# A change to a kernel

A Trainium2 kernel in Tile. Each change is traced through the code before it is run; then its result is given, and at the end why.

## The inputs

From the reference program:

~~~python
D_MODEL = 1024
BATCH = 1
SEQ = 512
DEPTH = 2
CTX_LEN = 256
GRID_W = 64
HEAD_DIM = 64
A_HEADS = 8
A_KV_HEADS = 2
A_WINDOW = 128
A_BLOCK = 128
B_HEADS = 8
NA_KH = 8
NA_KW = 16
NA_QCOLS = 16
NA_BAND = 32
C_HEADS = 4
C_DK = 128
C_DV = 128
D_HEADS = 4
D_DK = 64
D_DV = 128
D_GATE_RANK = 16
D_GATE_NORM = 16.0
CHUNK = 32
N_BRANCH = 4
D_FF = 4 * D_MODEL
ROPE_BASE = 10000.0
EPS = 1e-6
NEG_INF = -1e30
A_QW = A_HEADS * HEAD_DIM
A_KVW = A_KV_HEADS * HEAD_DIM
B_W = B_HEADS * HEAD_DIM
C_KW = C_HEADS * C_DK
C_VW = C_HEADS * C_DV
D_KW = D_HEADS * D_DK
D_VW = D_HEADS * D_DV
BRANCH_W = 512
IN_NAMES = ('a_q', 'a_k', 'a_v', 'b_q', 'b_k', 'b_v', 'c_q', 'c_f_fwd', 'c_f_bwd', 'c_i', 'c_g',
            'd_q', 'd_k', 'd_v', 'd_gk_fwd', 'd_gk_bwd', 'd_g', 'merge')
IN_SIZES = (A_QW, A_KVW, A_KVW, B_W, B_W, B_W, C_KW, C_KW, C_KW, C_VW, C_VW,
            D_KW, D_KW, D_VW, D_GATE_RANK, D_GATE_RANK, D_VW, N_BRANCH * D_MODEL)
IN_WIDTH = sum(IN_SIZES)
def setup_inputs(seed: int = 0) -> dict:
    key = jax.random.key(seed)
    ks = jax.random.split(key, 20)
    f32 = jnp.float32
    def nrm(k, shape, s):
        return jax.random.normal(k, shape, f32) * s
    return {
        'x': nrm(ks[0], (BATCH, SEQ, D_MODEL), 1.0),
        'c': nrm(ks[1], (BATCH, D_MODEL), 1.0),
        'ctx': nrm(ks[2], (BATCH, CTX_LEN, D_MODEL), 1.0),
        'c_ctx': nrm(ks[3], (D_MODEL,), 1.0),
        'w_mod': nrm(ks[4], (DEPTH, D_MODEL, 6 * D_MODEL), 0.5 * D_MODEL ** -0.5),
        'b_mod': nrm(ks[5], (DEPTH, 6 * D_MODEL), 0.02),
        'norm_gains': 1.0 + nrm(ks[6], (DEPTH, 4, D_MODEL), 0.1),
        'w_in': nrm(ks[7], (DEPTH, D_MODEL, IN_WIDTH), D_MODEL ** -0.5),
        'a_sink': nrm(ks[8], (DEPTH, A_HEADS), 0.5),
        'b_rel_bias': nrm(ks[9], (DEPTH, B_HEADS, 2 * NA_KH - 1, 2 * NA_KW - 1), 0.5),
        'c_lower_bounds': nrm(ks[10], (DEPTH, C_KW), 0.1),
        'c_norm': 1.0 + nrm(ks[11], (DEPTH, C_DV), 0.1),
        'd_gate_up': nrm(ks[12], (DEPTH, 2, D_GATE_RANK, D_KW), D_GATE_RANK ** -0.5),
        'd_gate_bias': nrm(ks[13], (DEPTH, 2, D_KW), 0.1),
        'd_norm': 1.0 + nrm(ks[14], (DEPTH, D_DV), 0.1),
        'w_branch': nrm(ks[15], (DEPTH, N_BRANCH, BRANCH_W, D_MODEL), BRANCH_W ** -0.5),
        'w_out': nrm(ks[16], (DEPTH, D_MODEL, D_MODEL), D_MODEL ** -0.5),
        'w_ff1': nrm(ks[17], (DEPTH, D_MODEL, D_FF), D_MODEL ** -0.5),
        'w_ff2': nrm(ks[18], (DEPTH, D_FF, D_MODEL), D_FF ** -0.5),
    }
def setup_inputs(seed=0):
    import zlib
    import numpy as np
    out = dict(_drawn_inputs(seed))
    spreads = {}
    factors = {'a_sink': 8.0, 'b_rel_bias': 4.307, 'c_lower_bounds': 8.0, 'd_gate_bias': 4.201}
    for name, (base, spread) in spreads.items():
        noise = np.random.default_rng([zlib.crc32(name.encode()), seed]).standard_normal(out[name].shape)
        drawn = base * np.exp(spread * noise) if base else spread * noise
        out[name] = __import__('jax').numpy.asarray(drawn.astype(out[name].dtype))
    for name, factor in factors.items():
        out[name] = (out[name] * factor).astype(out[name].dtype)
    return out
~~~

## The kernel

This version passes the check below. Parts that the changes do not touch are left out, as marked.

~~~python
from contextlib import ExitStack
import numpy as np
import concourse.bass as bass
import concourse.tile as tile
from concourse import mybir
F32 = mybir.dt.float32
F32R = mybir.dt.float32r
BF16 = mybir.dt.bfloat16
U8 = mybir.dt.uint8
AF = mybir.ActivationFunctionType
ALU = mybir.AluOpType
AX = mybir.AxisListType
D = 1024
NLAT = 512
NTOK = 768
DEPTH = 2
FF = 4096
EPS = 1e-6
# ... lines 19 to 23 left out
for _n, _s in _SIZES.items():
    _OFF[_n] = _o
    _o += _s
HALVES = ((0, 384), (384, 384))
LAT = ((0, 512),)
def run_all(gen):
    for _ in gen:
        pass
class Weights:
    NR, NH = 2, 4
    def __init__(self, b, wp, n):
        self.b, self.wp, self.n = b, wp, n
        self.specs = []
        self.pos = self.nsplit = self.ndma = self.freed = 0
        self.raw, self.parts = {}, {}
# ... lines 39 to 44 stand in the diff
        self.b.nc.sync.dma_start(t, self.wp[i])
        self.raw[i] = t
        self.ndma += 1
    def split(self):
        i = self.nsplit
        nc = self.b.nc
        while self.ndma <= i:
            self.dma()
        raw = self.raw.pop(i)
# ... lines 54 to 58 left out
        nc.scalar.activation(hi, raw, AF.Copy)
        self.credit += self.pool_share
        if self.credit >= 1.0:
            self.credit -= 1.0
            nc.gpsimd.tensor_tensor(lo, raw, hi.bitcast(F32), op=ALU.subtract)
        else:
# ... lines 65 to 74 stand in the diff
            self.extra = -1
            self.split()
            self.extra = 0
    def next(self, spec):
        i = self.pos
        self.specs.append(spec)
        self.pos += 1
        if self.nsplit <= i:
            self.split()
        self.fill()
        return self.parts.pop(i)
    def done(self, n=1):
        self.freed += n
class Builder:
    def __init__(self, tc, a, np_pieces):
# ... lines 90 to 92 left out
        self.side = []
        self.bank = 0
    def nm(self, s):
        self.uid += 1
        return f"{s}_{self.uid}"
    def u(self, name, dt=F32):
        return self.p.tile([128, 1536], dt, tag="u", name=self.nm(name))
    def v(self, name, dt=F32):
        return self.p.tile([128, 1024], dt, tag="v", name=self.nm(name))
    def small(self, shape, name, dt=F32):
        return self.sm.tile(shape, dt, tag="sm", name=self.nm(name))
    def t5(self, name):
        return self.p.tile([128, 512], F32, tag="t", name=self.nm(name))
    def psd(self, name="pd"):
        return self.pd.tile([128, 512], F32, tag="d", name=self.nm(name))
    def pss(self, name="ps"):
        return self.psS.tile([128, 1024], F32, tag="S", name=self.nm(name))
    def psq(self, name="pq"):
        return self.pq.tile([128, 512], F32, tag="q", name=self.nm(name))
    def step(self, n=1):
        for _ in range(n):
            while self.side:
                try:
                    next(self.side[0])
                    break
                except StopIteration:
                    self.side.pop(0)
    def drain(self, left=0):
        while len(self.side) > left:
            run_all(self.side.pop(0))
# ... lines 123 to 145 stand in the diff
        am = self.t5("amask")
# ... lines 147 to 154 stand in the diff
        c0, c1 = self.clb[:, 0, :], self.clb[:, 1, :]
        nc.vector.tensor_tensor(lb[:, 0], c0, c1, op=ALU.max)
        nc.vector.tensor_tensor(lb[:, 1], c0, lb[:, 0], op=ALU.subtract)
        nc.vector.tensor_tensor(lb[:, 2], c1, lb[:, 0], op=ALU.subtract)
        nc.scalar.activation(lb[:, 1:3], lb[:, 1:3], AF.Exp)
        nc.vector.tensor_tensor(lb[:, 0], lb[:, 1], lb[:, 2], op=ALU.add)
        nc.vector.reciprocal(lb[:, 0], lb[:, 0])
        nc.vector.tensor_tensor(lb[:, 1], lb[:, 1], lb[:, 0], op=ALU.mult)
        nc.vector.tensor_tensor(lb[:, 2], lb[:, 2], lb[:, 0], op=ALU.mult)
        nc.vector.tensor_tensor(lb[:, 3], lb[:, 1], lb[:, 2], op=ALU.add)
# ... lines 165 to 219 stand in the diff
                nc.tensor.matmul(ps[:, h * 512:(h + 1) * 512], self.ones, acc[w][:, h * 512:(h + 1) * 512],
                                 start=True, stop=True)
            t = self.v("gvec")
            nc.vector.tensor_tensor(t, ps, ng, op=ALU.mult)
# ... lines 224 to 285 stand in the diff
        nc = self.nc
        ss = self.small([128, 8], "ss")
        xn = self.u("xn")[:, :1024]
        nc.scalar.activation(xn, x, AF.Square, accum_out=ss[:, 0:1])
        r = self.rstd(ss[:, 0:1], 1, 1.0 / D)
        nc.vector.tensor_scalar(xn, x, r, None, op0=ALU.mult)
        yield
        ps = self.pss("xT")
        for k in range(8):
            nc.tensor.transpose(ps[:, k * 128:(k + 1) * 128], xn[:, k * 128:(k + 1) * 128], self.ident)
        h = xn
        for k in range(8):
            if k % 2:
                nc.scalar.activation(h[:, k * 128:(k + 1) * 128], ps[:, k * 128:(k + 1) * 128], AF.Identity,
                                     scale=sc[:, k:k + 1], bias=sh[:, k:k + 1])
            else:
                nc.vector.tensor_scalar(h[:, k * 128:(k + 1) * 128], ps[:, k * 128:(k + 1) * 128],
                                        sc[:, k:k + 1], sh[:, k:k + 1], op0=ALU.mult, op1=ALU.add)
        h3 = h.rearrange("p (k t) -> p k t", k=8)
        hi, lo = hT[0][:, :, t * 128:(t + 1) * 128], hT[1][:, :, t * 128:(t + 1) * 128]
# ... lines 306 to 309 left out
        return (self.hp.tile([128, 8, NTOK], F32R, tag="hh", name=self.nm("hTh")),
                self.hp.tile([128, 8, NTOK], F32R, tag="hl", name=self.nm("hTl")))
    def mm3(self, ps, whi, wlo, hhi, hlo, nk, M, t0, n, brk=True):
# ... lines 313 to 315 left out
        for w, h in ((whi, hlo), (wlo, hhi), (whi, hhi)):
            for k in range(nk):
                nc.tensor.matmul(ps[:M, :n], w(k)[:, :M], h(k, t0, n), start=(i == 0), stop=(i == tot - 1))
# ... lines 319 to 321 left out
    def proj(self, l, *items):
        W = self.W
        hh, hl = self.hT
        ws = {}
        for r in range(max(len(it[1]) for it in items)):
            for i, (cols, halves, evac, M) in enumerate(items):
                if r >= len(halves):
                    continue
                if r == 0:
                    ws[i] = [w.rearrange("p (k c) -> p k c", k=8) for w in W.next(("in", l, tuple(cols)))]
                hi3, lo3 = ws[i]
                t0, n = halves[r]
                ps = self.psd()
                yield from self.mm3(ps, lambda k: hi3[:, k], lambda k: lo3[:, k],
                                    lambda k, t, m: hh[:, k, t:t + m], lambda k, t, m: hl[:, k, t:t + m], 8, M, t0, n)
                evac(ps, t0, n)
# ... lines 338 to 343 stand in the diff
        return f
    def ev_silu(self, dst):
        def f(ps, t0, n):
            self.nc.scalar.activation(dst[:, t0:t0 + n], ps[:, :n], AF.Sigmoid)
            self.nc.vector.tensor_tensor(dst[:, t0:t0 + n], dst[:, t0:t0 + n], ps[:, :n], op=ALU.mult)
        return f
    def ev_perm(self, dst, scale=1.0):
        def f(ps, t0, n):
            nl = min(n, NLAT - t0)
            o = dst[:, :NLAT].rearrange("p (c r) -> p r c", r=8)[:, t0 // 64:(t0 + nl) // 64, :]
            self.nc.scalar.activation(o, ps[:, :nl].rearrange("p (r c) -> p r c", c=64), AF.Copy, scale=scale)
            if nl < n:
                self.nc.scalar.activation(dst[:, NLAT:NLAT + n - nl], ps[:, nl:n], AF.Copy, scale=scale)
# ... lines 357 to 361 left out
    def decay_ap(self, pt, pn, b, first, n):
        if first == "q":
            off, xs = 1, pn - 1
        else:
            off, xs = pn + 1, -(pn + 1)
        return bass.AP(pt.tensor, pt.offset + off, [pt.ap[0], (2, n), (xs, 2), (0, b)])
    def rec(self, l, R, ys):
# ... lines 369 to 387 left out
        for lev in range(8):
            b = 1 << (lev - 1) if lev else 0
            pss = []
# ... lines 391 to 406 left out
            if lev:
# ... lines 408 to 412 left out
                src = pt[:, :2 * pn].rearrange("p (x m e) -> p x m e", x=2, e=2)
# ... lines 414 to 429 left out
        for x in range(2):
            sq = seqs[x]
# ... lines 432 to 448 left out
        for hh, (r0, dk, zs) in enumerate(heads):
# ... lines 450 to 464 left out
            ss = self.small([128, 8], "oss")
# ... lines 466 to 469 left out
            nc.vector.tensor_tensor(on[:, :n].rearrange("p (k v) -> p k v", v=128), o3,
                                    r[:, :, None].to_broadcast([128, nout, 128]), op=ALU.mult)
            yield
            pt2 = self.pss("oT")
            for blk in range(nout):
                c = slice(blk * 128, (blk + 1) * 128)
                nc.tensor.transpose(pt2[:, c], on[:, c], self.ident)
            nc.vector.scalar_tensor_tensor(ys[hh][:, :n], pt2[:, :n], R["gain"], zs[:, NTOK:NTOK + n],
                                           op0=ALU.mult, op1=ALU.mult)
            yield
    def halves(self, l, ctx):
        return HALVES if (l == 0 or ctx) else LAT
    def cols(self, name, c0, n=128):
        o = _OFF[name] + c0
        return range(o, o + n)
    def d_gates(self, l, first):
        nc = self.nc
        z = self.u("zgk")
        gup = z[:, NTOK:NTOK + 256]
        nc.sync.dma_start(gup[:48], self.a["gup"][l])
# ... lines 490 to 496 stand in the diff
            for x in range(2):
                j = 1 - x
                for t0, n in HALVES:
                    ps = self.psd()
                    nc.tensor.matmul(ps[:, :n], gup[32 * j:32 * j + 16, p * 128:(p + 1) * 128],
                                     z[32 * j:32 * j + 16, t0:t0 + n], start=True, stop=True)
                    nc.scalar.activation(Fs[p][:, x * NTOK + t0:x * NTOK + t0 + n], ps[:, :n], AF.Identity,
                                         bias=self.gbias[:, l, j * 2 + p:j * 2 + p + 1])
                yield
        for p in range(2):
            nc.scalar.activation(tmp[p], Fs[p], AF.Abs)
        for p in range(2):
            nc.scalar.activation(tmp[p], tmp[p], AF.Exp, scale=-1.0)
        for p in range(2):
            nc.scalar.activation(tmp[p], tmp[p], AF.Ln, bias=1.0)
            nc.vector.scalar_tensor_tensor(Fs[p], Fs[p], 0.0, tmp[p], op0=ALU.min, op1=ALU.subtract)
        for p in range(2):
            nc.scalar.activation(Fs[p], Fs[p], AF.Exp, scale=1.0 / 16)
        self.dF = Fs
        yield
    def d_pair(self, l, p, ys):
# ... lines 518 to 521 left out
        def ev_k(ps, t0, n):
            nc.scalar.activation(KR[:, t0:t0 + n], ps[:, :n], AF.Copy)
            nc.vector.tensor_copy(KR[:, NTOK + t0:NTOK + t0 + n], KR[:, t0:t0 + n])
            nc.scalar.activation(ksum[:, t0:t0 + n], ps[:, :n], AF.Copy, scale=2.0)
        few = self.halves(l, False)
        if l:
            few = ((0, 256), (256, 256))
        items = [(self.cols("d_k", p * 128), HALVES, ev_k, 128),
                 (self.cols("d_q", p * 128), few, self.ev_copy(q, 0.125), 128)]
        for i in range(2):
            items.append((self.cols("d_v", (2 * p + i) * 128), HALVES, self.ev_copy(zs[i]), 128))
        if p == 0:
            yield from self.d_gates(l, items[:3])
        else:
            yield from self.proj(l, *items[:3])
        yield from self.proj(l, items[3])
        for i in range(2):
            yield from self.proj(l, (self.cols("d_g", (2 * p + i) * 128), self.halves(l, False),
                                     self.ev_silu(zs[i][:, NTOK:]), 128))
        R = dict(KR=KR, F=self.dF[p], q=q, ksum=ksum, heads=[(0, 64, zs[0]), (64, 64, zs[1])],
                 gain=self.gain[:, l * 2 + 1:l * 2 + 2])
        self.side.append(self.rec(l, R, ys))
    def c_head(self, l, h, ys):
        nc = self.nc
        KR, F, qk, zs = self.u("KR"), self.u("F"), self.u("qk"), self.u("zs")
        q, ksum = qk[:, :NTOK], qk[:, NTOK:]
        lb, om = self.lb[:, h:h + 1], self.omlb[:, h:h + 1]
        def ev_f(fx, kx):
            def f(ps, t0, n):
                fd = F[:, fx * NTOK + t0:fx * NTOK + t0 + n]
                kd = KR[:, kx * NTOK + t0:kx * NTOK + t0 + n]
                nc.scalar.activation(fd, ps[:, :n], AF.Sigmoid)
                nc.scalar.activation(kd, ps[:, :n], AF.Sigmoid, scale=-1.0)
                if l:
                    nc.vector.tensor_scalar(fd, fd, om, lb, op0=ALU.mult, op1=ALU.add)
                    nc.vector.tensor_scalar(kd, kd, om, None, op0=ALU.mult)
            return f
        yield from self.proj(l, (self.cols("c_ff", h * 128), HALVES, ev_f(1, 0), 128))
# ... lines 560 to 574 left out
    def a_proj(self, l, ys):
# ... lines 576 to 582 left out
        for i in range(4):
            cols = list(self.cols("a_q", i * 64, 64)) + list(self.cols("a_q", (i + 4) * 64, 64))
# ... lines 585 to 597 left out
    def a_att(self, l, q, k, v, ys):
        nc = self.nc
        ps = self.pss("avT")
# ... lines 601 to 614 left out
        def qk(i, h):
# ... lines 616 to 621 left out
            else:
# ... lines 623 to 625 left out
                for j, kk in enumerate(kb):
                    side = None
                    if kk == i - 1:
                        side = 0
                    elif kk == i + 1 and kk < 4:
                        side = 1
# ... lines 632 to 639 left out
            nm, ls, _ = blocks[i]
# ... lines 641 to 646 left out
        def tr(i, h):
            P, kb = state[(i, h)]
            state[(i, h)] = (self.softmax_tail(P, len(kb), None), kb)
        def pv(i, h):
# ... lines 651 to 654 left out
            O = blocks[i][2]
# ... lines 656 to 660 left out
        def fin(i):
            nm, ls, O = blocks.pop(i)
# ... lines 663 to 671 left out
        def out(i, y):
            pt = self.pss("ayT")
            for kb in range(4):
                nc.tensor.transpose(pt[:, kb * 128:(kb + 1) * 128], y[:, kb * 128:(kb + 1) * 128], self.ident)
            for kb in range(4):
                nc.scalar.activation(ys[kb][:, i * 128:(i + 1) * 128], pt[:, kb * 128:(kb + 1) * 128], AF.Copy)
        done = []
# ... lines 679 to 702 left out
    def b_att(self, l, p, q, k, z, y):
# ... lines 704 to 714 left out
        nm = self.small([128, 12], "bnm")
# ... lines 716 to 719 left out
        O = {}
        def qk(h, jj):
# ... lines 722 to 742 left out
            for i in range(2):
                j = 2 * jj + i
                nc.scalar.activation(P[:, i * w:(i + 1) * w], v3[:, i, :], AF.Exp, bias=nm3[:, j, h:h + 1],
                                     accum_out=ls3[:, j, h:h + 1])
            st[(h, jj)] = (P, w // 128)
        def tr(h, jj):
            P, nb = st[(h, jj)]
            st[(h, jj)] = (self.softmax_tail(P, 2 * nb, None), nb)
# ... lines 751 to 775 left out
        def out(jj, t):
            pt = self.pss("byT")
            for i in range(2):
                nc.tensor.transpose(pt[:, i * 128:(i + 1) * 128], t[:, i * 128:(i + 1) * 128], self.ident)
            if jj == 2:
                nc.scalar.activation(y[:, NLAT:NTOK], pt[:, :256], AF.Copy)
            else:
                o = y[:, :NLAT].rearrange("p (r c) -> p c r", c=64)[:, jj * 32:(jj + 1) * 32, :]
                nc.scalar.activation(o, pt[:, :256].rearrange("p (c r) -> p c r", r=8), AF.Copy)
        done = []
# ... lines 786 to 800 left out
    def split_y(self, ys, n, scale=None):
# ... lines 802 to 809 left out
    def merge(self, l, j, ys, acc, n_range, brs, last=None):
        nc, W = self.nc, self.W
        hh, hl = self.hT
# ... lines 813 to 850 left out
        for _ in gen:
# ... lines 852 to 855 left out
    def layer(self, l):
        nc, W = self.nc, self.W
        ntile = 6 if l == 0 else 4
        n = ntile * 128
        yd = [self.u("yd") for _ in range(2)]
        yd = [yd[i // 2][:, (i % 2) * NTOK:(i % 2 + 1) * NTOK] for i in range(4)]
        W.pool_share = 0.0
        self.go(self.d_pair(l, 0, yd[0:2]), 1)
        W.pool_share = 0.5
# ... lines 865 to 870 left out
            self.go(self.c_head(l, h, yc[h:h + 1]), 1)
        while len(self.side) > 1:
            self.step()
        ysd = self.split_y(yd, n)
        accs = [self.u("acc") for _ in range(4)]
# ... lines 876 to 883 stand in the diff
        ya = [ya[i // 2][:, (i % 2) * NTOK:(i % 2 + 1) * NTOK] for i in range(4)]
        self.go(self.a_proj(l, ya), 1)
        ysc = self.split_y(yc, n)
        self.go(self.merge(l, 2, ysc, acc, range(8), {}), 2)
        self.drain()
        yb = [self.u("yb") for _ in range(2)]
        yb = [yb[i // 2][:, (i % 2) * NTOK:(i % 2 + 1) * NTOK] for i in range(4)]
        ysa = self.split_y(ya, n)
        for p in range(4):
            self.go(self.b_proj(l, p, yb), 1)
            self.go(self.merge(l, 0, ysa, acc, range(2 * p, 2 * p + 2), {}), 1)
# ... lines 895 to 897 left out
        def last(i):
            t = self.u("accsp", F32R)
            nc.scalar.activation(t[:, :n], acc[i][:, :n], AF.Copy, scale=0.5)
            nc.vector.scalar_tensor_tensor(t[:, NTOK:NTOK + n], acc[i][:, :n], 0.5, t[:, :n].bitcast(F32),
                                           op0=ALU.mult, op1=ALU.subtract)
# ... lines 903 to 916 left out
    def w_out(self, l, accsp, ntile, G):
        nc, W = self.nc, self.W
        src = self.x_src(l, 0)
        dst = self.x_src(l, 1)
        y0 = [self.u("y0") for _ in range((ntile + 2) // 3)]
        ss = self.small([128, 12], "wss")
        hT = None
        for half in range(2):
            ws = []
            for i in range(4):
                ws.append(W.next(("out", l, half, 2 * i)))
            ws = [(hi.rearrange("p (k c) -> p k c", k=2), lo.rearrange("p (k c) -> p k c", k=2)) for hi, lo in ws]
            if half == 1:
                hT = self.new_hT()
                W.more()
            for t in range(ntile):
# ... lines 933 to 944 left out
                else:
                    xt = self.u("xt")
# ... lines 947 to 959 left out
        self.hT = hT
    def resid(self, l, t, xt, y0, y1, ss, dst, hT, grp, urgent):
        nc = self.nc
        r = self.rstd(ss, 1, 1.0 / D)
        xt = xt[:, :1024]
# ... lines 965 to 974 left out
    def ff1(self, l, pieces, halves):
        nc, W = self.nc, self.W
        hh, hl = self.hT
        ws, gts = {}, {}
        for t0, m in halves:
# ... lines 980 to 996 left out
    def mlp(self, l, ntile):
        nc, W = self.nc, self.W
        nw = 2 if l == 0 else 1
        y2 = [self.u("y2") for _ in range(ntile)]
        NB = FF // 128
        src, dst = self.x_src(l, 1), (self.x_src(1, 0) if l == 0 else None)
        ss = self.small([128, 12], "mss")
        G = []
        groups = [(2 * i, 2) for i in range(NB // 2 - 2)] + [(NB - 4, 4)]
# ... lines 1006 to 1011 left out
        def down(lo, n, first, last):
            ws = [W.next(("ff2", l, lo + e)) for e in range(n)]
# ... lines 1014 to 1017 left out
            for t in range(ntile):
# ... lines 1019 to 1032 left out
                else:
                    self.step()
                    g = G[0 if t < 4 else 1]
                    xt = self.u("xt")
                    nc.sync.dma_start(xt[:, :1024], src[t])
                    for h in range(2):
                        c = slice(h * 512, (h + 1) * 512)
                        nc.vector.tensor_tensor(d[:, c], d[:, c], ps[:, c], op=ALU.add)
                        nc.scalar.activation(xt[:, 1024:], d[:, c], AF.Square,
                                             accum_out=ss[:, 2 * t + h:2 * t + h + 1])
                        nc.gpsimd.tensor_tensor(d[:, c], d[:, c], g[:, c], op=ALU.mult)
                    s1 = self.small([128, 8], "s1")
                    nc.vector.tensor_tensor(s1[:, 0:1], ss[:, 2 * t:2 * t + 1], ss[:, 2 * t + 1:2 * t + 2], op=ALU.add)
                    d_ = dst[t] if l == 0 else self.a["out"][t * 128:(t + 1) * 128, :]
                    self.side.append(self.resid(l, t, xt, d[:, :512], d[:, 512:], s1[:, 0:1], d_, hTn, 0, t >= ntile - 2))
                    self.step()
                yield
            W.done(n)
            for e in range(n):
                del gts[lo + e]
            if last:
                self.hT = hTn
# ... lines 1055 to 1062 stand in the diff
                self.go(up(*groups[i + 1]), 0.45)
            if last:
                self.drain()
                run_all(down(lo, n, False, True))
            else:
                self.go(down(lo, n, i == 0, False), 0.45)
        self.drain()
    def build(self):
        tc, nc, a = self.tc, self.nc, self.a
        with ExitStack() as es:
# ... lines 1073 to 1077 left out
            self.pq = pool("pq", 1, **PS)
            self.cp = pool("cp", 1)
            self.hp = pool("hp", 1)
            self.w = Pools(es, tc, dict(wr=4, wh=4, wl=4))
            self.sm = pool("sm", 16)
            dr = pool("dr", 1, space=bass.MemoryType.DRAM)
            self.xdram = [dr.tile([NTOK, D], F32, name=f"xd{i}") for i in range(3)]
            self.p = Pools(es, tc, dict(u=13, v=4, t=3))
# ... lines 1086 to 1091 stand in the diff
            assert self.W.pos == self.W.n, (self.W.pos, self.W.n)
class Pools:
    def __init__(self, es, tc, bufs):
        self.pools = {k: es.enter_context(tc.tile_pool(name="p" + k, bufs=n)) for k, n in bufs.items()}
    def tile(self, shape, dt, tag, name):
        return self.pools[tag].tile(shape, dt, tag=tag, name=name)
def _pack(specs, inp):
    w_in, w_branch = inp["w_in"], inp["w_branch"]
    w_out, w_ff1, w_ff2 = inp["w_out"], inp["w_ff1"], inp["w_ff2"]
    out = np.zeros((len(specs), 128, 1024), np.float32)
    for i, s in enumerate(specs):
        kind, l = s[0], s[1]
        if kind == "in":
            cols = s[2]
            dst = out[i].reshape(128, 8, 128)
            c = 0
            while c < len(cols):
                e = c + 1
                if cols[c] < 0:
# ... lines 1111 to 1129 left out
def _consts():
# ... lines 1131 to 1149 left out
    rope = np.stack([np.concatenate([cos, cos], 0), np.concatenate([sin, sin], 0)], 1)
    c["rope"] = np.ascontiguousarray(rope.astype(f))
    return c
def _btab(rel):
    starts = (0, 8, 24, 32)
    out = np.full((DEPTH, 4, 128, 2, 3, 256), NEG, np.float32)
    qc, qr = np.arange(128) // 8, np.arange(128) % 8
    kc, kr = np.arange(256) // 8, np.arange(256) % 8
    for typ, j in enumerate((0, 1, 3)):
        qcol = 16 * j + qc
        kcol = starts[j] + kc
        cs = np.clip(qcol - 8, 0, 48)
        ok = (kcol[None] >= cs[:, None]) & (kcol[None] < cs[:, None] + 16)
        dc = np.clip(kcol[None] - qcol[:, None], -15, 15) + 15
        dr = kr[None] - qr[:, None] + 7
        iq, ik = np.nonzero(ok)
        v = rel[:, :, dr[iq, ik], dc[iq, ik]]
        for p in range(4):
            for h in range(2):
                out[:, p, iq, h, typ, ik] = v[:, 2 * p + h]
    return out.reshape(DEPTH, 4, 128, 2, 768)
def _arrays(inp, specs):
    g = np.asarray
    A = dict(_consts())
    A["wp"] = _pack(specs, inp)
# ... lines 1175 to 1184 stand in the diff
    A["sink"] = g(inp["a_sink"])
    A["btab"] = _btab(g(inp["b_rel_bias"]))
    A["clb"] = g(inp["c_lower_bounds"]).reshape(2, 4, 128).transpose(2, 0, 1)
    A["gain"] = np.stack([g(inp["c_norm"])[0], g(inp["d_norm"])[0], g(inp["c_norm"])[1], g(inp["d_norm"])[1]], 1)
    gu = np.zeros((2, 48, 256), np.float32)
    for j in range(2):
        gu[:, 32 * j:32 * j + 16] = g(inp["d_gate_up"])[:, j]
    A["gup"] = gu
    A["gbias"] = g(inp["d_gate_bias"]).reshape(2, 4, 128).transpose(2, 0, 1)
# ... lines 1194 to 1200 stand in the diff
    import concourse.bacc as bacc
    nc = bacc.Bacc("TRN2", target_bir_lowering=False, num_devices=1)
    a = {}
    for k, s in dict(_SHAPES, wp=(N_PIECES, 128, 1024)).items():
        a[k] = nc.dram_tensor("in_" + k, s, F32, kind="ExternalInput").ap()
    a["out"] = nc.dram_tensor("out_x", (NLAT, D), F32, kind="ExternalOutput").ap()
# ... lines 1207 to 1209 left out
    return nc, b.W.specs
def kernel(**inputs):
    from concourse.bass_utils import run_bass_kernel_spmd
    inp = {k: np.asarray(v) for k, v in inputs.items()}
    nc, specs = _program()
    arrays = {"in_" + k: v for k, v in _arrays(inp, specs).items()}
    r = run_bass_kernel_spmd(nc, [arrays], core_ids=[0])
    return np.asarray(r.results[0]["out_x"]).reshape(1, NLAT, D)
~~~

## The check

Each version is built for the chip and then run in the instruction-level simulator with its race detector on. The run must end, and the outputs must be finite and agree with the reference within bounds. A version can fail by a data race, a semaphore race, a deadlock, NaN or inf, wrong values, a read of memory that it has not written, or a refusal by the build. The simulator fills memory that was never written with NaN and refuses most reads of bytes that still belong to an earlier tile. Tile gives a tile its slot at its first write; tiles of one tag take their slots in the order in which the code first writes them, while other ready work may be reordered; a deadlock over slots is found when the kernel is built.

## Change 1, to the kernel above

~~~diff
--- before.py
+++ after.py
@@ -39,6 +39,7 @@
         self.pool_share = 0.0
         self.credit = 0.0
         self.extra = 0
+        self.hold = False
     def dma(self):
         i = self.ndma
         t = self.b.w.tile([128, 1024], F32, tag="wr", name=f"wr{i}")
@@ -65,10 +66,10 @@
             nc.vector.tensor_tensor(lo, raw, hi.bitcast(F32), op=ALU.subtract)
         self.parts[i] = (hi, lo)
         self.nsplit += 1
-        while self.ndma < min(self.n, self.nsplit + self.NR):
+        while not self.hold and self.ndma < min(self.n, self.nsplit + self.NR):
             self.dma()
     def fill(self):
-        while self.nsplit < self.n and self.nsplit - self.freed < self.NH:
+        while not self.hold and self.nsplit < self.n and self.nsplit - self.freed < self.NH:
             self.split()
     def more(self):
         if self.nsplit < self.n:
@@ -123,23 +124,32 @@
     def finish(self, gen):
         while gen in self.side:
             run_all(self.side.pop(0))
-    def consts(self):
+    def load(self, name, shape, src, dt=F32):
+        t = self.cp.tile(shape, dt, name=name)
+        self.nc.gpsimd.dma_start(t, src)
+        return t
+    def consts_first(self):
         nc, a, cp = self.nc, self.a, self.cp
-        def load(name, shape, src, dt=F32):
-            t = cp.tile(shape, dt, name=name)
-            nc.gpsimd.dma_start(t, src)
-            return t
-        self.ident = load("ident", [128, 128], a["ident"])
-        self.ngT = load("ngT", [128, 4, 8], a["ngT"])
-        self.bmod = load("bmod", [128, 2, 8], a["bmod"])
+        self.ident = self.load("ident", [128, 128], a["ident"])
+        self.ngT = self.load("ngT", [128, 4, 8], a["ngT"])
+        self.bmod = self.load("bmod", [128, 2, 6, 8], a["bmod"])
+        self.mhalf = cp.tile([128, 8], F32, name="mhalf")
+        nc.gpsimd.memset(self.mhalf, -0.5)
         self.ones = cp.tile([128, 128], F32, name="ones")
         nc.gpsimd.memset(self.ones, 1.0)
+        self.n1 = cp.tile([128, 4, 8], F32, name="n1")
+        for l in range(2):
+            for i, g in enumerate((1, 4)):
+                nc.vector.scalar_tensor_tensor(self.n1[:, 2 * l + i], self.bmod[:, l, g], 1.0, self.ngT[:, 2 * l + i],
+                                               op0=ALU.add, op1=ALU.mult)
+    def consts(self):
+        nc, a, cp, load = self.nc, self.a, self.cp, self.load
+        self.gbias = load("gbias", [128, 2, 4], a["gbias"])
+        self.gain = load("gain", [128, 4], a["gain"])
         lm = self.v("lmask")
         nc.gpsimd.dma_start(lm.rearrange("p (b t) -> p b t", b=8), a["lmask"])
         self.lmask = cp.tile([128, 8, 128], U8, name="lmask8")
         nc.vector.tensor_copy(self.lmask, lm.rearrange("p (b t) -> p b t", b=8))
-        self.gbias = load("gbias", [128, 2, 4], a["gbias"])
-        self.gain = load("gain", [128, 4], a["gain"])
         self.clb = load("clb", [128, 2, 4], a["clb"])
         self.rope = load("rope", [128, 2, 512], a["rope"])
         self.sink = load("sink", [128, 2, 8], a["sink"].partition_broadcast(128))
@@ -147,8 +157,6 @@
         nc.gpsimd.dma_start(am[:, :256], a["amask"])
         self.amask = cp.tile([128, 256], BF16, name="amaskb")
         self.identb = cp.tile([128, 128], BF16, name="identb")
-        self.mhalf = cp.tile([128, 8], F32, name="mhalf")
-        nc.gpsimd.memset(self.mhalf, -0.5)
         nc.vector.tensor_copy(self.amask, am[:, :256])
         nc.vector.tensor_copy(self.identb, self.ident)
         lb = cp.tile([128, 6, 4], F32, name="lb")
@@ -165,55 +173,64 @@
         nc.vector.tensor_tensor(lb[:, 4], lb[:, 3], lb[:, 1], op=ALU.subtract)
         nc.vector.tensor_scalar(lb[:, 5], lb[:, 4], -1.0, 1.0, op0=ALU.mult, op1=ALU.add)
         self.lb, self.omlb = lb[:, 4], lb[:, 5]
-    def silu_c(self):
-        nc, cp = self.nc, self.cp
-        s = cp.tile([128, 8, 2], F32, name="csig")
-        nc.scalar.activation(s, self.cvec, AF.Sigmoid)
-        nc.vector.tensor_tensor(s, s, self.cvec, op=ALU.mult)
-        self.sc = s
-    def mod_piece(self, l, g, k):
+    def mod_dot(self, t, cb, dst, junk):
+        nc = self.nc
+        for w, c in enumerate(cb):
+            nc.vector.scalar_tensor_tensor(junk, t, 1.0, c, op0=ALU.mult, op1=ALU.mult, accum_out=dst[:, w:w + 1])
+    def mod_end(self, l, g, nw, mods, k=slice(None)):
+        nc = self.nc
+        d = mods[:, g, k, :nw]
+        n = d.shape[1]
+        if g in (1, 4):
+            i = 2 * l + (g == 4)
+            ng, n1 = (t[:, i, k, None].to_broadcast([128, n, nw]) for t in (self.ngT, self.n1))
+            nc.vector.tensor_tensor(d, d, ng, op=ALU.mult)
+            nc.vector.tensor_tensor(d, d, n1, op=ALU.add)
+        else:
+            nc.vector.tensor_tensor(d, d, self.bmod[:, l, g, k, None].to_broadcast([128, n, nw]), op=ALU.add)
+    def wmT(self, l, g, k):
         t = self.w.tile([128, 1024], F32, tag="wr", name=self.nm("wm"))
-        self.nc.sync.dma_start(t, self.a["w_mod"][l, k * 128:(k + 1) * 128, g * 1024:(g + 1) * 1024])
+        self.nc.sync.dma_start(t, self.a["wmT"][l * 4 + (0, 1, None, 2, 3)[g], k])
         return t
-    def mod_acc(self, l, g, nw, acc):
-        nc = self.nc
+    def mod_feature(self, groups, mods):
+        nc = self.nc
+        cb = [self.v("cb") for _ in range(max(n for _, _, n in groups))]
+        for w, c in enumerate(cb):
+            nc.sync.dma_start(c, self.cdram[w].partition_broadcast(128))
+        junk = self.v("mj")
+        jobs = [(l, g, nw, k) for l, g, nw in groups for k in range(8)]
+        ts = [self.wmT(*jobs[0][:2], 0)]
+        yield
+        for i, (l, g, nw, k) in enumerate(jobs):
+            if i + 1 < len(jobs):
+                ts.append(self.wmT(*jobs[i + 1][:2], jobs[i + 1][3]))
+            self.mod_dot(ts.pop(0), cb[:nw], mods[:, g, k], junk)
+            if k == 7:
+                self.mod_end(l, g, nw, mods)
+            yield
+    def mod_gate(self, l, g, nw, out):
+        nc = self.nc
+        acc = [self.v("macc") for _ in range(nw)]
+        ng = self.u("ngb")[:, :1024]
+        nc.sync.dma_start(ng, self.a["norm_gains"][l, 1 if g == 2 else 3].partition_broadcast(128))
         for w in range(nw):
             nc.gpsimd.memset(acc[w], 0.0)
             nc.sync.dma_start(acc[w][0:1, :], self.a["b_mod"][l:l + 1, g * 1024:(g + 1) * 1024])
-        ts = [self.mod_piece(l, g, 0)]
+        def piece(k):
+            t = self.w.tile([128, 1024], F32, tag="wr", name=self.nm("wm"))
+            nc.sync.dma_start(t, self.a["wmg"][l, g // 3, k])
+            return t
+        ts = [piece(0)]
         yield
         for k in range(8):
             if k < 7:
-                ts.append(self.mod_piece(l, g, k + 1))
+                ts.append(piece(k + 1))
             t = ts.pop(0)
             for w in range(nw):
                 nc.vector.scalar_tensor_tensor(acc[w], t, self.sc[:, k, w:w + 1], acc[w], op0=ALU.mult, op1=ALU.add)
             yield
         for _ in range(4):
             yield
-    def mod_feature(self, l, g, nw, mods):
-        nc = self.nc
-        acc = [self.v("macc") for _ in range(nw)]
-        yield from self.mod_acc(l, g, nw, acc)
-        ps = self.psq("modT")
-        for k in range(8):
-            for w in range(nw):
-                nc.tensor.matmul(ps[:, 2 * k + w:2 * k + w + 1], acc[w][:, k * 128:(k + 1) * 128], self.ones[:, 0:1],
-                                 start=True, stop=True)
-        p3 = ps[:, :16].rearrange("p (k w) -> p k w", w=2)[:, :, :nw]
-        dst = mods[:, g, :, :nw]
-        if g in (1, 4):
-            ng = self.ngT[:, l * 2 + (g == 4), :, None].to_broadcast([128, 8, nw])
-            nc.vector.scalar_tensor_tensor(dst, p3, 1.0, ng, op0=ALU.add, op1=ALU.mult)
-        else:
-            nc.vector.tensor_copy(dst, p3)
-        yield
-    def mod_gate(self, l, g, nw, out):
-        nc = self.nc
-        acc = [self.v("macc") for _ in range(nw)]
-        ng = self.u("ngb")[:, :1024]
-        nc.sync.dma_start(ng, self.a["norm_gains"][l, 1 if g == 2 else 3].partition_broadcast(128))
-        yield from self.mod_acc(l, g, nw, acc)
         for w in range(nw):
             ps = self.pss("gv")
             for h in range(2):
@@ -224,62 +241,69 @@
             out.append(t)
         yield
     def start(self):
-        nc, cp = self.nc, self.cp
-        self.cvec = cp.tile([128, 8, 2], F32, name="cvec")
-        nc.sync.dma_start(self.cvec, self.a["cvec"])
-        self.silu_c()
+        nc, cp, a = self.nc, self.cp, self.a
+        cb = [self.v("cb") for _ in range(2)]
+        for w in range(2):
+            nc.sync.dma_start(cb[w], a["crow"][w].partition_broadcast(128))
+        cvec = cp.tile([128, 8, 2], F32, name="cvec")
+        nc.scalar.dma_start(cvec, a["cvec"])
+        self.consts_first()
+        sg = self.v("csig")
+        for w in range(2):
+            nc.scalar.activation(sg, cb[w], AF.Sigmoid)
+            nc.vector.tensor_tensor(cb[w], cb[w], sg, op=ALU.mult)
+        self.sc = cp.tile([128, 8, 2], F32, name="csilu")
+        nc.scalar.activation(self.sc, cvec, AF.Sigmoid)
+        nc.vector.tensor_tensor(self.sc, self.sc, cvec, op=ALU.mult)
+        junk = self.v("mj")
+        wm = [self.wmT(0, g, k) for k in range(2) for g in range(2)]
         src = self.x_src(0, 0)
         xs = []
         for t in range(6):
             xt = self.u("xt")[:, :1024]
             nc.scalar.dma_start(xt, src[t])
             xs.append(xt)
-        self.consts()
-        n1 = self.small([128, 8], "n1")
-        nc.vector.scalar_tensor_tensor(n1, self.bmod[:, 1], 1.0, self.ngT[:, 0], op0=ALU.add, op1=ALU.mult)
-        xTu = [self.u("xT") for _ in range(4)]
-        xT = [xTu[i // 2][:, (i % 2) * NTOK:(i % 2 + 1) * NTOK] for i in range(8)]
         ss = self.small([128, 8], "ss")
-        for t, xt in enumerate(xs):
-            nc.scalar.activation(xTu[t % 4][:, :1024], xt, AF.Square, accum_out=ss[:, t:t + 1])
-            r = self.rstd(ss[:, t:t + 1], 1, 1.0 / D)
-            nc.vector.tensor_scalar(xt, xt, r, None, op0=ALU.mult)
         hT = self.hT = self.new_hT()
-        def tr(k):
+        def mod(k):
+            for g in range(2):
+                self.mod_dot(wm.pop(0), cb, self.mods[:, g, k], junk)
+                self.mod_end(0, g, 2, self.mods, slice(k, k + 1))
+        def norm():
+            for t, xt in enumerate(xs):
+                jk = self.t5("sq")
+                for h in range(2):
+                    nc.scalar.activation(jk, xt[:, h * 512:(h + 1) * 512], AF.Square, accum_out=ss2[:, 2 * t + h:2 * t + h + 1])
+                nc.gpsimd.tensor_tensor(ss[:, t:t + 1], ss2[:, 2 * t:2 * t + 1], ss2[:, 2 * t + 1:2 * t + 2], op=ALU.add)
+                r = self.rstd(ss[:, t:t + 1], 1, 1.0 / D, nc.gpsimd)
+                nc.scalar.activation(xt, xt, AF.Copy, scale=r)
+        ss2 = self.small([128, 12], "ss2")
+        def first(k):
+            if k == 0:
+                mod(0)
+                norm()
+            elif k < 7:
+                wm.extend(self.wmT(0, g, k + 1) for g in range(2))
+            if k < 7:
+                mod(k + 1)
             px = self.pss("xT")
             for t, xt in enumerate(xs):
                 nc.tensor.transpose(px[:, t * 128:(t + 1) * 128], xt[:, k * 128:(k + 1) * 128], self.ident)
-            nc.scalar.activation(xT[k], px[:, :NTOK], AF.Copy)
-        def mod(k):
-            pq = self.psq("mod")
-            for g in range(2):
-                t = self.w.tile([128, 1024], F32, tag="wr", name=self.nm("wm"))
-                nc.sync.dma_start(t, self.a["wm0"][2 * k + g])
-                for kk in range(8):
-                    nc.tensor.matmul(pq[:, 2 * g:2 * g + 2], t[:, kk * 128:(kk + 1) * 128], self.sc[:, kk, :],
-                                     start=(kk == 0), stop=(kk == 7))
-            nc.vector.tensor_tensor(self.mods[:, 0, k], pq[:, 0:2], self.bmod[:, 0, k:k + 1].to_broadcast([128, 2]),
-                                    op=ALU.add)
-            nc.vector.scalar_tensor_tensor(self.mods[:, 1, k], pq[:, 2:4], self.ngT[:, 0, k:k + 1],
-                                           n1[:, k:k + 1].to_broadcast([128, 2]), op0=ALU.mult, op1=ALU.add)
-        def out(k):
-            for w, (a, b) in enumerate(((0, NLAT), (NLAT, NTOK))):
-                nc.vector.tensor_scalar(xT[k][:, a:b], xT[k][:, a:b], self.mods[:, 1, k, w:w + 1],
-                                        self.mods[:, 0, k, w:w + 1], op0=ALU.mult, op1=ALU.add)
-            nc.scalar.activation(hT[0][:, k], xT[k], AF.Copy)
-            nc.vector.tensor_tensor(hT[1][:, k], xT[k], hT[0][:, k].bitcast(F32), op=ALU.subtract)
-        for k in range(8):
-            mod(k)
-            if k:
-                tr(k - 1)
-                out(k - 1)
-        tr(7)
-        out(7)
-        self.W.fill()
-    def rstd(self, ss, n, scale):
+            h = self.v("h0")[:, :NTOK]
+            for w, (t0, t1) in enumerate(((0, NLAT), (NLAT, NTOK))):
+                nc.scalar.activation(h[:, t0:t1], px[:, t0:t1], AF.Identity, scale=self.mods[:, 1, k, w:w + 1],
+                                     bias=self.mods[:, 0, k, w:w + 1])
+            nc.scalar.activation(hT[0][:, k], h, AF.Copy)
+            nc.gpsimd.tensor_tensor(hT[1][:, k], h, hT[0][:, k].bitcast(F32), op=ALU.subtract)
+            if k == 7:
+                for w in range(2):
+                    nc.sync.dma_start(self.cdram[w:w + 1], cb[w][0:1, :])
+                self.consts()
+        self.first = first
+    def rstd(self, ss, n, scale, eng=None):
         nc = self.nc
         r = self.small([128, 8], "rstd")
-        nc.vector.tensor_scalar(r[:, :n], ss, scale, EPS, op0=ALU.mult, op1=ALU.add)
+        (eng or nc.vector).tensor_scalar(r[:, :n], ss, scale, EPS, op0=ALU.mult, op1=ALU.add)
         nc.gpsimd.tensor_tensor(r[:, :n], r[:, :n], self.mhalf[:, :n], op=ALU.pow)
         return r[:, :n]
     def norm_h(self, x, t, hT, sc, sh, urgent):
@@ -338,6 +362,29 @@
                 if r == len(halves) - 1:
                     W.done()
                 yield
+    def proj_first(self, l, *items):
+        nc, W = self.nc, self.W
+        hh, hl = self.hT
+        W.hold = True
+        ws = [[w.rearrange("p (k c) -> p k c", k=8) for w in W.next(("in", l, tuple(it[0])))] for it in items]
+        ps2 = self.pss("pd2")
+        ps = [self.psd(), self.psd(), self.psd(), ps2[:, :512], ps2[:, 512:], self.psq()]
+        jobs = [(i, t0, n) for i, it in enumerate(items) for t0, n in it[1]]
+        self.first(0)
+        for k in range(8):
+            if k < 7:
+                self.first(k + 1)
+            for (i, t0, n), p in zip(jobs, ps):
+                M = items[i][3]
+                for x, (w_, h_) in enumerate(((0, hl), (1, hh), (0, hh))):
+                    nc.tensor.matmul(p[:M, :n], ws[i][w_][:, k, :M], h_[:, k, t0:t0 + n],
+                                     start=(k == 0 and x == 0), stop=(k == 7 and x == 2))
+            yield
+        for (i, t0, n), p in zip(jobs, ps):
+            items[i][2](p, t0, n)
+        W.done(len(items))
+        W.hold = False
+        yield
     def ev_copy(self, dst, scale=1.0):
         def f(ps, t0, n):
             self.nc.scalar.activation(dst[:, t0:t0 + n], ps[:, :n], AF.Copy, scale=scale)
@@ -490,7 +537,7 @@
         cols = list(self.cols("gk_f", 0, 16)) + [-1] * 16 + list(self.cols("gk_b", 0, 16)) + [-1] * 80
         def ev(ps, t0, n):
             nc.scalar.activation(z[:48, t0:t0 + n], ps[:48, :n], AF.Copy)
-        yield from self.proj(l, (cols, HALVES, ev, 48), *first)
+        yield from (self.proj if l else self.proj_first)(l, (cols, HALVES, ev, 48), *first)
         Fs = [self.u(f"F{p}") for p in range(2)]
         tmp = [self.u(f"Fe{p}") for p in range(2)]
         for p in range(2):
@@ -876,8 +923,7 @@
         acc = [accs[i // 2][:, (i % 2) * NTOK:(i % 2 + 1) * NTOK] for i in range(8)]
         nw = 2 if l == 0 else 1
         if l == 0:
-            for g in (3, 4):
-                self.side.append(self.mod_feature(0, g, 2, self.mods))
+            self.side.append(self.mod_feature([(0, 3, 2), (0, 4, 2)], self.mods))
         self.go(self.merge(l, 3, ysd, acc, range(8), {}), 1)
         self.drain()
         ya = [self.u("ya") for _ in range(2)]
@@ -1055,8 +1101,7 @@
         self.go(up_first(4))
         self.side.append(self.mod_gate(l, 5, nw, G))
         if l == 0:
-            for g in (0, 1, 3, 4):
-                self.side.append(self.mod_feature(1, g, 2 if g < 2 else 1, self.mods1))
+            self.side.append(self.mod_feature([(1, 0, 2), (1, 1, 2), (1, 3, 1), (1, 4, 1)], self.mods1))
         for i, (lo, n) in enumerate(groups):
             last = i == len(groups) - 1
             if not last and i:
@@ -1086,6 +1131,7 @@
             self.W = Weights(self, a["wp"], self.np_pieces)
             self.mods = self.cp.tile([128, 6, 8, 2], F32, name="mods0")
             self.mods1 = self.cp.tile([128, 6, 8, 2], F32, name="mods1")
+            self.cdram = dr.tile([2, D], F32, name="cdram")
             self.start()
             for l in range(DEPTH):
                 self.layer(l)
@@ -1175,10 +1221,12 @@
     A["x"] = g(inp["x"])[0]
     A["ctx"] = g(inp["ctx"])[0]
     A["cvec"] = np.stack([g(inp["c"])[0].reshape(8, 128).T, g(inp["c_ctx"]).reshape(8, 128).T], -1)
-    A["b_mod"] = g(inp["b_mod"])
-    A["w_mod"] = g(inp["w_mod"])
-    A["bmod"] = g(inp["b_mod"])[0, :2 * D].reshape(2, 8, 128).transpose(2, 0, 1)
-    A["wm0"] = g(inp["w_mod"])[0, :, :2 * D].reshape(8, 128, 2, 8, 128).transpose(3, 2, 1, 0, 4).reshape(16, 128, 1024)
+    A["crow"] = np.stack([g(inp["c"])[0], g(inp["c_ctx"])])
+    bm, wm = g(inp["b_mod"]), g(inp["w_mod"]).reshape(2, D, 6, D)
+    A["b_mod"] = bm
+    A["bmod"] = bm.reshape(2, 6, 8, 128).transpose(3, 0, 1, 2)
+    A["wmg"] = wm[:, :, [2, 5]].transpose(0, 2, 1, 3).reshape(2, 2, 8, 128, D)
+    A["wmT"] = wm[:, :, [0, 1, 3, 4]].transpose(0, 2, 3, 1).reshape(8, 8, 128, D)
     A["norm_gains"] = g(inp["norm_gains"])
     ng = g(inp["norm_gains"])[:, [0, 2]].reshape(4, 8, 128)
     A["ngT"] = ng.transpose(2, 0, 1)
@@ -1194,7 +1242,8 @@
     return {k: np.ascontiguousarray(v) for k, v in A.items()}
 _SHAPES = dict(x=(512, 1024), ctx=(256, 1024), cvec=(128, 8, 2), b_mod=(2, 6144), norm_gains=(2, 4, 1024),
                ngT=(128, 4, 8), sink=(2, 8), btab=(2, 4, 128, 2, 768), clb=(128, 2, 4), gain=(128, 4),
-               gup=(2, 48, 256), gbias=(128, 2, 4), ident=(128, 128), w_mod=(2, 1024, 6144), bmod=(128, 2, 8), wm0=(16, 128, 1024),
+               gup=(2, 48, 256), gbias=(128, 2, 4), ident=(128, 128), crow=(2, 1024),
+               bmod=(128, 2, 6, 8), wmg=(2, 2, 8, 128, 1024), wmT=(8, 8, 128, 1024),
                lmask=(128, 8, 128), amask=(128, 256), rope=(128, 2, 512))
 N_PIECES = 342
 def _program():
~~~

### Trace

1. The hunks in order.
 - `Weights.hold`: gates prefetch in `split` and `fill` (tags `wr`, `wh`, `wl`).
 - `consts_first`/`consts`: `ident`, `ngT`, `bmod` [128,2,6,8], `mhalf`, `ones` and `n1` come first; the masks, `gbias` and the rest come later.
 - `mod_dot`, `mod_end`, `wmT`, `mod_feature`: modulation by Vector dot products. Tags `wr`, `v`; DRAM `cdram`.
 - `mod_gate`: reads `wmg` instead of `w_mod`.
 - `start`: `cb`, `csig`, `mj`, `h0` (tag `v`), `xt` (tag `u`), `sq` (tag `t`); defines `first(k)`; no `W.fill()`.
 - `rstd`: optional engine.
 - `proj_first`: three `d` tiles, one `S` tile of two banks, one `q` tile, eight k steps.
 - `d_gates`: uses `proj_first` when `l` is 0.
 - `layer`, `mlp`: grouped `mod_feature`. `build`: `cdram` [2,1024].
 - `_arrays`, `_SHAPES`: `crow`, `bmod`, `wmg`, `wmT`.

2. Hold and the `wr` ring (4 slots). `start` writes four `wm` tiles, (g,k) = (0,0),(1,0),(0,1),(1,1). Then `proj_first` sets `W.hold = True` and `W.next` runs once per item, loading raws 0, 1, and so on.
 Does raw 0 wait for a `wm` tile whose reader comes later in the code? Yes: the reader is `mod_dot` in `first(0)`. That `mod_dot` depends only on `wm`, `cb` and `junk`, so it is ready work and may go ahead of the stalled `lo` subtract. Its completion frees the slot for raw 0. In `first(1)` the tiles for k=2 take slots freed by `wm` or by split raws; a raw is freed by its own `hi` and `lo`. With hold on, no extra raw enters between. No cycle appears here.

3. Tag `v`, 4 slots: `cb`, `cb`, `csig`, `mj`. `h0` of k=0 takes the slot of `csig`, whose last reader is the second `cb` multiply. `h0` of k=1 waits for the Scalar and Pool readers of `h0` k=0, which need nothing later. `mj` ends in `first(6)`, at `mod(7)`. `cb` ends with the `cdram` stores in `first(7)`, followed by `lmask`. This ring moves.

4. Modulation values. `mod_dot` multiplies `t` (features on partitions, 1024 inputs free) by the broadcast silu row and accumulates into `mods[:, g, k]`. For g=1, `d*ng + n1` with `n1 = (bmod+1)*ngT` equals `(dot+b+1)*ng`, as before. `wmT` row `l*4 + (0,1,None,2,3)[g]` matches `wm[:, :, [0,1,3,4]]`, transposed and reshaped to (8,8,128,1024): l=0,g=3 gives 2, l=1,g=4 gives 7. `wmg[l, g//3]` gives 0 for g=2 and 1 for g=5. All indices hold.
 `cdram` is stored in `first(7)` before any `mod_feature` loads it, and Tile tracks the tile's dependency.

5. Early constants. `mhalf` is read by `rstd` inside `norm`, and `consts_first` writes it before. `ident` is loaded there too. `gbias` is read in `d_gates` after `proj_first`, thus after `consts()` in `first(7)`. The name `ss2` is bound before `first(0)` calls `norm`. The Pool instructions (`tensor_scalar`, add, `hT[1]` subtract) read SBUF only; the PSUM tile `px` is read by Scalar. The Trainium skill's PSUM page bars GpSimd from PSUM, and no new line breaks that.

6. PSUM tag `S`. In order of first write: px0, px1, `ps2` (first matmul at k=0), px2 and onward. If two slots exist, `ps2` takes px0's slot once Scalar has read it, and the later px tiles share the other. The two halves of `ps2` are 512 fp32 columns each, one bank apiece, so their `start` flags do not clear each other. The pool counts of `pd` and `psS` are left out, so the need for three live `d` tiles cannot be checked against them.

7. Job list of `proj_first`, run by hand. `d_pair` builds
 `items = [(d_k, HALVES, ...), (d_q, few, ...)]` and then appends `(self.cols("d_v", (2 * p + i) * 128), HALVES, self.ev_copy(zs[i]), 128)` for i=0,1. It calls `self.d_gates(l, items[:3])`, so `first` holds d_k, d_q and d_v for head 0. `d_gates` calls `proj_first(l, (cols, HALVES, ev, 48), *first)`: four items.
 At l=0, `few = self.halves(l, False)` returns `HALVES`, and `if l:` does not shorten it. So every item has two halves, and
 `jobs = [(i, t0, n) for i, it in enumerate(items) for t0, n in it[1]]`
 has 4 × 2 = 8 entries: gk (0,0,384),(0,384,384); d_k (1,...) twice; d_q (2,...) twice; d_v (3,0,384),(3,384,384).
 `ps = [self.psd(), self.psd(), self.psd(), ps2[:, :512], ps2[:, 512:], self.psq()]` has 6 entries.

8. Does some line handle the last two jobs? The matmul loop is `for (i, t0, n), p in zip(jobs, ps)`, and `zip` stops at 6. Trip k=0 issues 18 matmuls, for items 0, 1 and 2; k=4 the same; k=7 the same. Item 3 gets no matmul.
 The evacuation is again `zip(jobs, ps)`: `items[i][2](p, t0, n)` runs for i = 0, 0, 1, 1, 2, 2. `ev_copy(zs[0])` never runs. Piece 3 is fetched, and `W.done(len(items))` frees four, so the weight accounting stays consistent and nothing stops there.

9. Could `zs[0]` be filled elsewhere? After `d_gates`, `self.proj(l, items[3])` is d_v of head 1, into `zs[1]`. The following loop writes `zs[i][:, NTOK:]` through `ev_silu`, which is the d_g half. No printed line in `d_pair` writes `zs[0][:, :NTOK]` for l=0, p=0. The lines 518 to 521, which make the tiles, are left out, but they precede the projection and cannot hold its result. The old call to `proj` iterated every item and half, and there item 3 was written.

10. Who reads these columns? `heads=[(0, 64, zs[0]), (64, 64, zs[1])]` goes to `rec`, which forms the recurrence output from each head's `zs`. The printed part reads the gate as `zs[:, NTOK:NTOK + n]`. The reads of the value half lie in left-out lines of `rec`, but d_v is projected for no other use, and `zs[1]` gets its values in the same place.
 By then the `zs[0]` tile has a slot, because `ev_silu` wrote its upper half. Its lower 768 columns (3072 bytes per partition) either hold an earlier `u` tile's bytes, such as an `xt` that wrote columns 0 to 1023, or were never written. Both are refused reads.

11. Remaining places. `mod_feature` with four groups has 32 jobs, with one tile of lookahead. `cb` has two tiles, and `cb[:nw]` fits nw=1. `mod_end` runs at k==7 of each group. Nothing there fails earlier than layer 0, pair 0.

12. Weighing. The `wr` ring crossing is a possible stall, but it closes through ready `mod_dot` work. The unseen `pd` count stays open. The 8-against-6 `zip` is certain on every schedule: the head-0 value columns of `zs[0]` have no writer, and the recurrence of the first `d_pair` reads them. The forecast is a refused read of unwritten or stale bytes; NaN further on would be the lesser form of the same fault.

Verdict before the run: it reads memory that it has not written, or goes out of bounds (chance of passing: 3 in 100).

### Result

The version deadlocked.

~~~text
DeadlockException: Deadlock detected!
Tile mj_1248_11527 (needed by I-11597, InstTensorScalarPtr from kernel.py::179) is waiting for a slot of tag 'v' of pool 'pv' (bufs=4); all of that tag's slots are held by cb_1246_11523, cb_1247_11524, gvec_1241_11486, gvec_1243_11491.
Tile wr131_11726 (needed by I-11727, InstDMACopy from kernel.py::46) is waiting for a slot of tag 'wr' of pool 'pwr' (bufs=4); all of that tag's slots are held by wm_1249_11528, wm_1254_11595, wm_1257_11627, wm_1263_11701.
If the tiles on a line above must be live at the same time, raise bufs= for their tag or give some of them another tag.
  line 1263, in kernel: nc, specs = _program()
  line 1256, in _program: with tile.TileContext(nc) as tc:
~~~

## Trying a fix

Tag `v` has 4 slots. In the layer 0 `mlp`, `mod_gate(l, 5, nw, G)` is queued first and leaves two `gvec` tiles, presumably held until the final `down`. The grouped `mod_feature` then takes two `cb` and wants `mj_1248`: five tiles. Its `mod_dot` cannot run, so four `wm` tiles fill `wr` and `wr131` waits; the final `down` needs later weights. The old generator took only two `macc`. The added `junk` tile set this off. A repair must free `cb` and `mj` before `gvec` is written. Queueing `mod_feature` first does that without a fifth 4 KiB slot. Steps 7 and 8 also hold: `proj_first` has eight jobs for six PSUM regions, so its third `first` item must go through `proj`.

~~~diff
--- before.py
+++ after.py
@@ -538,5 +538,9 @@
         def ev(ps, t0, n):
             nc.scalar.activation(z[:48, t0:t0 + n], ps[:48, :n], AF.Copy)
-        yield from (self.proj if l else self.proj_first)(l, (cols, HALVES, ev, 48), *first)
+        if l:
+            yield from self.proj(l, (cols, HALVES, ev, 48), *first)
+        else:
+            yield from self.proj_first(l, (cols, HALVES, ev, 48), *first[:2])
+            yield from self.proj(l, *first[2:])
         Fs = [self.u(f"F{p}") for p in range(2)]
         tmp = [self.u(f"Fe{p}") for p in range(2)]
@@ -1100,7 +1104,7 @@
                 self.hT = hTn
         self.go(up_first(4))
-        self.side.append(self.mod_gate(l, 5, nw, G))
         if l == 0:
             self.side.append(self.mod_feature([(1, 0, 2), (1, 1, 2), (1, 3, 1), (1, 4, 1)], self.mods1))
+        self.side.append(self.mod_gate(l, 5, nw, G))
         for i, (lo, n) in enumerate(groups):
             last = i == len(groups) - 1
~~~

`mod_feature` now needs three `v` slots and releases them before `mod_gate` needs two `macc` and two `gvec`, which is four. The drain before the last `down` still fills `G`. Three items give six jobs for six regions, and the piece order is unchanged. The new risk is that `ngb` takes a `u` slot later, beside six `y2` and the feed-forward tiles in left-out lines. Slots look sufficient, but a further hidden fault in values is possible. Chance of passing: 76 in 100.

The patched version passed the check.

The run confirms the two hunks together; neither was tested alone, and the patched version was not run on a chip. The patch cures the fault and gives up the gate's place ahead of `mod_feature`, plus head 0's value item in `proj_first`. "A repair must free `cb` and `mj` before `gvec` is written" is too strong: the message also offers more `bufs` or another tag. The read of `gvec` through `G` in `down` is printed; that it waits for the final `down` rested on the condition of its branch, which is left out.

## Why change 1 failed

The deciding rule, which the message bears out: a tag's slot frees only after its tile's last use, and first writes keep code order. Before the change, two `macc` beside two `gvec` just filled the four slots of `v`.

The second fault has its own rule, from the code: `zip` stops at its shorter list, so jobs beyond the six PSUM regions are neither computed nor evacuated. The old `proj` took a fresh tile for every item and half, which protected those columns.

On a chip. The build stops while the instructions are being ordered, so no program exists and nothing reaches a chip.

The trace in hindsight. Step 11 went wrong: "`cb[:nw]` fits nw=1. `mod_end` runs at k==7 of each group. Nothing there fails earlier than layer 0, pair 0." It named the two `cb` tiles but never counted the `v` tiles against their slots, and left out the `gvec` tiles of the gate queued ahead. Step 3 counted `v` only inside `start`. The printed code had `v=4`, `t = self.v("gvec")` followed by `out.append(t)`, two `cb` plus `mj`, the order of the two `side.append` calls, and `g = G[0 if t < 4 else 1]` in the last `down`.

Step 2 looked at `wr` only where `wm` meets `proj_first`, not in `mlp`.

Steps 7 to 9 hold: the value columns of `zs[0]` had no writer. Step 10's "Both are refused reads" is too broad: by the check's wording most reads of bytes of an earlier tile are refused, not all, while memory never written is filled with NaN. The patched version lacks this fault, since `first[:2]` gives six jobs. Its symptom was never run alone. Step 12 ranked it first, although a build deadlock precedes any simulated read.

To carry over. When a rewritten side generator holds more tiles of a shared tag, add the tiles left alive by generators queued before it, up to their last reader, and check whether that reader itself waits for the new generator, directly or through a ring that the new generator fills.
